# A change to a kernel

A Trainium2 kernel in raw Bass. Each change is traced through the code before it is run; then its result is given, and at the end why.

## The inputs

From the reference program:

~~~python
D_MODEL = 1024
BATCH = 1
SEQ = 1024
DEPTH = 1
DEC_BATCH = 8
DEC_SEQ = 8
PAST_LEN = 2048
PAGE_SIZE = 128
MIX_WIDTH = D_MODEL
DA_WIDTH = MIX_WIDTH // 2
DA_HEAD_DIM = 64
DA_HEADS = DA_WIDTH // (2 * DA_HEAD_DIM)
HG_WIDTH = MIX_WIDTH - DA_WIDTH
HG_EXPAND = 128
HG_HEADS = HG_WIDTH // HG_EXPAND
HG_DV = HG_WIDTH // HG_HEADS
HG_CHUNK = 64
Q_BLOCK = 128
N_GROUPS = 4
EXPERTS_PER_GROUP = 4
N_EXPERTS = N_GROUPS * EXPERTS_PER_GROUP
TOP_K_INNER = 2
EXPERT_FF = D_MODEL // 4
IN_COLS = 3 * DA_WIDTH + 4 * HG_WIDTH
EPS = 1e-6
NEG_INF = -1e30
kernel_name = "hymba_diffattn_hgrn2_hiermoe_step"
~~~

The reference program's inputs, by name, type and shape:

~~~text
x_prompt: float32 [1, 1024, 1024]
x_sample: float32 [8, 8, 1024]
cache_k: float32 [1, 160, 128, 4, 128]
cache_v: float32 [1, 160, 128, 4, 128]
state_hgrn: float32 [1, 8, 4, 128, 128]
page_table: int32 [8, 16]
norm1_w: float32 [1, 1024]
w_in: float32 [1, 1024, 3584]
q_norm_w: float32 [1, 64]
k_norm_w: float32 [1, 64]
lambda_q1: float32 [1, 64]
lambda_k1: float32 [1, 64]
lambda_q2: float32 [1, 64]
lambda_k2: float32 [1, 64]
subln_w: float32 [1, 128]
hg_lb: float32 [2, 512]
hg_norm_w: float32 [1, 128]
w_out: float32 [1, 1024, 1024]
norm2_w: float32 [1, 1024]
w_router_grp: float32 [1, 1024, 4]
b_router_grp: float32 [1, 4]
w_router_exp: float32 [1, 1024, 16]
b_router_exp: float32 [1, 16]
w_gate: float32 [1, 16, 1024, 256]
w_up: float32 [1, 16, 1024, 256]
w_down: float32 [1, 16, 256, 1024]
~~~

## The kernel

This version passes the check below. Parts that the changes do not touch are left out, as marked.

~~~python
from contextlib import ExitStack
import concourse.bass as bass
from concourse import mybir
F32 = mybir.dt.float32
F32R = mybir.dt.float32r
I32 = mybir.dt.int32
U8 = mybir.dt.uint8
ALU = mybir.AluOpType
ACT = mybir.ActivationFunctionType
AX = mybir.AxisListType
D = 1024
KD = D // 128
SEQ = 1024
NT = SEQ // 128
DB, DS = 8, 8
NS = DB * DS
TOK = SEQ + NS
TILES = NT + 1
GROUPS = [(0, 384), (384, 384), (768, 320)]
HEADS = 4
# ... lines 21 to 29 left out
LEVELS = 7
# ... lines 31 to 38 left out
class Steps:
    def __init__(self, eng, sem):
        self.eng, self.sem, self.n, self.turn, self.per = eng, sem, 0, 0, 0
# ... lines 42 to 44 left out
    def wait(self):
        self.eng.wait_ge(self.sem, self.turn * self.per + self.n)
    def begin(self, turn, per):
        self.turn, self.per, self.start = turn, per, self.n
    def end(self, turns):
        assert self.n - self.start == self.per, (self.n - self.start, self.per)
        self.n = self.start + turns * self.per
        self.turn, self.per = 0, 0
# ... lines 53 to 56 left out
def build(nc, a, out):
    with ExitStack() as ctx:
        m = Named()
        sb = lambda n, s, dt=F32: ctx.enter_context(nc.sbuf_tensor(n, s, dt))
        m.ident = sb("ident", [128, 128])
        m.ones = sb("ones", [128, 128])
        m.halves = sb("halves", [128, 128])
        m.causal = sb("causal", [128, 128])
        m.eps = sb("eps", [128, 1])
# ... lines 66 to 74 left out
        m.mixT = sb("mixT", [128, KD, TOK])
        m.qbd = sb("qbd", [128, HEADS, DB, 32])
        m.kS = sb("kS", [128, HEADS, NS])
        m.hn_rows = nc.dram_tensor("hn_rows", (TOK, D), F32, kind="Internal").ap()
        m.slot_rows = nc.dram_tensor("slot_rows", (SLOTS * 128, 1), F32, kind="Internal").ap()
        m.expert_rows = nc.dram_tensor("expert_rows", (SLOTS * 128, D), F32, kind="Internal").ap()
        m.zT = nc.dram_tensor("zT", (3, HEADS, 128, TOK), F32, kind="Internal").ap()
        m.zi = nc.dram_tensor("zi", (HEADS, TOK, 128), F32, kind="Internal").ap()
        m.ps = ctx.enter_context(nc.psum_tensor("ps", [128, 8, 512], F32))
        m.z_stored, m.v_stored = (ctx.enter_context(nc.semaphore(n)) for n in ("z_stored", "v_stored"))
        with ExitStack() as early:
            m.xh = early.enter_context(nc.sbuf_tensor("xh", [128, KD, TOK], F32R))
            m.xl = early.enter_context(nc.sbuf_tensor("xl", [128, KD, TOK], F32R))
# ... lines 88 to 92 left out
        with ExitStack() as late:
            m.xT = late.enter_context(nc.sbuf_tensor("xT", [128, KD, TOK], F32))
# ... lines 95 to 107 left out
    sb = lambda n, s, dt=F32: ctx.enter_context(nc.sbuf_tensor(n, s, dt))
    made = []
    def sem(n):
        made.append(ctx.enter_context(nc.semaphore(n)))
        return made[-1]
    sem.made = made
# ... lines 114 to 119 left out
def norm_phase(nc, a, m):
    with ExitStack() as ctx:
        sb, sem = scope(nc, ctx)
# ... lines 123 to 160 left out
        def _(pool):
            step = Steps(pool, pool_step)
            for t, v in ((m.ident, 0.0), (m.ones, 1.0 / 128), (m.halves, 0.0), (m.causal, 0.0), (m.eps, EPS)):
# ... lines 164 to 172 left out
            step(pool.memset(m.halves[0:64, 0:64], 1.0 / 64))
            step.wait()
            step(pool.memset(m.halves[64:128, 64:128], 1.0 / 64))
            step.wait()
            pool.sem_inc(split, 2)
            def rest(t, u, n):
                pool.wait_ge(rounded, t + 1)
                tok = bass.ds(t * 128, n)
                pool.tensor_tensor(m.xl[:, :, tok], xt[:, u, :, 0:n], m.xh[:, :, tok], ALU.subtract).then_inc(split, 1)
            with pool.Fori(0, NT // 2) as j:
# ... lines 183 to 188 left out
        def _(sp):
            def load(t, u, free):
                if free is not None:
                    sp.wait_ge(xs_ready, free)
                n = 128 if not isinstance(t, int) or t < NT else NS
# ... lines 194 to 197 left out
            with nc.allow_non_contiguous_dma("small weight vectors"):
                for dst, src in SMALL:
                    sp.dma_start(dst, src).then_inc(w_in, 16)
            with sp.Fori(1, NT // 2) as j:
# ... lines 202 to 205 left out
        def _(act):
            step = Steps(act, act_step)
            def scale_tile(t, u, n, turn):
                act.wait_ge(x_in[u], turn * 16 + 16)
                step(act.activation(junk[0:n, :], xb[0:n, u, :], ACT.Square, accum_out=ss[0:n, u:u + 1]))
                step.wait()
                step(act.activation(rs[0:n, u:u + 1], ss[0:n, u:u + 1], ACT.Ln, scale=1.0 / D, bias=m.eps[0:n, :]))
                step.wait()
                step(act.activation(rs[0:n, u:u + 1], rs[0:n, u:u + 1], ACT.Exp, scale=-0.5))
                step.wait()
                if not isinstance(t, int) or t >= 2:
# ... lines 217 to 222 left out
            with act.Fori(1, NT // 2) as j:
                step.begin(j - 1, 6)
                for u in range(2):
                    scale_tile(j * 2 + u, u, 128, j)
                step.end(NT // 2 - 1)
            scale_tile(NT, 0, NS, NT // 2)
            act.wait_ge(small, 1)
            act.activation(dots[:, :], dots[:, :], ACT.Exp).then_inc(small_exp, 1)
            act.activation(hb[:, :, :], hb[:, :, :], ACT.Exp).then_inc(small_exp, 1)
        @block.tensor
        def _(pe):
            pe.wait_ge(pool_step, POOL_ALL)
            def transpose_tile(t, u, n):
                pe.wait_ge(xs_ready, t + 1)
                for b in range(2):
                    if not isinstance(t, int) or t >= 2:
# ... lines 239 to 246 left out
            with pe.Fori(1, NT // 2) as j:
# ... lines 248 to 251 left out
        def _(dve):
# ... lines 253 to 261 left out
            step(dve.tensor_reduce(dots[:, :], prod[:, :, :], AX.X, ALU.add))
# ... lines 263 to 266 left out
            def evacuate(t, u, n):
# ... lines 268 to 274 left out
                dve.tensor_copy(m.xh[:, :, bass.ds(t * 128, n)], xt[:, u, :, 0:n]).then_inc(rounded, 1)
            with dve.Fori(0, NT // 2) as j:
# ... lines 277 to 290 left out
def proj_phase(nc, a, out, m):
# ... lines 292 to 295 left out
    with ExitStack() as ctx:
        sb, sem = scope(nc, ctx)
# ... lines 298 to 314 left out
        def _(sp):
            with sp.Fori(0, HEADS) as t:
                for n in range(NC):
                    sp.wait_ge(w_ready, t * NC + n + 1)
                    sp.sem_inc(sp_gate, 1)
                    sp.dma_start(w[:, n, :, :], w_in_d[:, :, bass.ds(t * 128 + FIRST[n], 128)]).then_inc(w_in[n], 16)
                    if n == 1:
                        sp.wait_ge(wv_ready, t + 1)
                        sp.sem_inc(sp_gate, 1)
                        for j, c in enumerate(FIRST_V):
                            sp.dma_start(wv[:, :, j * 128:j * 128 + 128], w_in_d[:, :, bass.ds(t * 128 + c, 128)]).then_inc(wv_in, 16)
        @block.gpsimd
        def _(pool):
# ... lines 328 to 333 left out
            with pool.Fori(0, HEADS) as t:
# ... lines 335 to 339 left out
                pool.dma_start(m.zi[t, SEQ:TOK, :], vs[0:NS, NT, 128:256]).then_inc(v_stored, 16)
# ... lines 341 to 343 left out
        def _(pe):
            def project(t, n):
# ... lines 346 to 348 left out
                for k in range(KD):
                    for i, (left, right) in enumerate(((wh, m.xh), (wh, m.xl), (wl, m.xh))):
                        for g, (c0, w0) in enumerate(GROUPS):
                            ins = pe.matmul(m.ps[:, 3 * u + g, 0:w0], left[:, u, k, :], right[:, k, c0:c0 + w0],
                                            start=(k == 0 and i == 0), stop=(k == KD - 1 and i == 2))
                ins.then_inc(z_done, 1)
            def project_v(t, j):
                pe.wait_ge(v_read, t * TILES + j + (2 if j == 0 else 1))
                for k in range(KD):
                    for i, (left, right) in enumerate(((m.xh, wvh), (m.xh, wvl), (m.xl, wvh))):
                        ins = pe.matmul(m.ps[0:rows(j), 6 + j % 2, 0:256], left[:, k, cols(j)], right[:, k, :],
# ... lines 360 to 363 left out
            with pe.Fori(0, HEADS) as t:
# ... lines 365 to 370 left out
        def _(act):
# ... lines 372 to 375 left out
            def read(t, n):
                act.wait_ge(z_done, t * NC + n + 3)
                for g, (c0, w0) in enumerate(GROUPS):
                    dst = m.mixT[:, bass.ds(t + HEADS * n, 1), c0:c0 + w0].squeeze(1)
                    ins = act.activation(dst, m.ps[:, 3 * n + g, 0:w0], ACT.Copy)
                ins.then_inc(z_read, 1)
            act.sem_inc(z_read, 2)
            with act.Fori(0, HEADS) as t:
# ... lines 384 to 391 left out
        def _(dve):
# ... lines 393 to 398 left out
            with dve.Fori(0, HEADS) as t:
# ... lines 400 to 407 left out
def attention_phase(nc, a, out, m):
# ... lines 409 to 411 left out
    with ExitStack() as ctx:
        sb, sem = scope(nc, ctx)
        sq, sk, rq, rk, qT, kT = (sb(f"a_{n}", [128, TOK]) for n in ("sq", "sk", "rq", "rk", "qT", "kT"))
# ... lines 415 to 419 left out
        oT = sb("a_oT", [128, SEQ])
        so = sb("a_so", [128, SEQ])
        ro = sb("a_ro", [128, SEQ])
# ... lines 423 to 427 left out
        zs = sb("a_zs", [128, TOK])
# ... lines 429 to 438 left out
        q_ready, k_ready = sem("a_q_ready"), sem("a_k_ready")
# ... lines 440 to 442 left out
        scored, max_ready, exp_done = sem("a_scored"), sem("a_max_ready"), sem("a_exp_done")
        a_ready, at_done, at_ready, av_done = sem("a_a_ready"), sem("a_at_done"), sem("a_at_ready"), sem("a_av_done")
        o_squared, o_meaned, o_read, ro_ready = (sem(n) for n in ("a_o_squared", "a_o_meaned", "a_o_read", "a_ro_ready"))
        head_done = sem("a_head_done")
# ... lines 447 to 451 left out
        def _(sp):
# ... lines 453 to 456 left out
            with sp.Fori(0, HEADS) as h:
                def load_w(n):
                    sp.wait_ge(w_ready, h * NZ + n + 1)
                    sp.sem_inc(sp_gate, 1)
                    sp.dma_start(w[:, :, :], w_in_d[:, :, bass.ds(h * 128 + FIRST[n], 128)]).then_inc(w_in, 16)
                load_w(0)
                sp.wait_ge(o_squared, h + 1)
# ... lines 464 to 472 left out
        def _(pool):
# ... lines 474 to 477 left out
            with pool.Fori(0, HEADS) as h:
                pool.wait_ge(q_ready, h + 1)
                for mm in range(2):
                    o = m.qbd[64 * mm:64 * mm + 64, h, :, 8 * mm:8 * mm + 8]
                    i = qT[64 * mm:64 * mm + 64, SEQ:TOK].rearrange("p (b t) -> p b t", b=DB)
# ... lines 483 to 485 left out
                pool.tensor_copy(m.kS[:, h, :], kT[:, SEQ:TOK]).then_inc(saved, 1)
# ... lines 487 to 494 left out
        def _(pe):
            def mean(n, s, banks):
                for (c0, w0), b in zip(GROUPS, banks):
                    last = pe.matmul(m.ps[:, b, 0:w0], m.halves[:, :], s[:, c0:c0 + w0], start=True, stop=True)
                last.then_inc(meaned[n], 1)
            pe.sem_inc(at_done, 1)
            with pe.Fori(0, HEADS) as h:
                pe.wait_ge(o_read, h + 1)
# ... lines 503 to 511 left out
                def project(q):
# ... lines 513 to 516 left out
                    for k in range(KD):
                        for j, (left, right) in enumerate(((wh, m.xh), (wh, m.xl), (wl, m.xh))):
                            ins = pe.matmul(m.ps[:, 7, 0:w0], left[:, n % 2, k, :], right[:, k, c0:c0 + w0],
                                            start=(k == 0 and j == 0), stop=(k == KD - 1 and j == 2))
                    ins.then_inc(z_done, 1)
                def score(i):
                    L = (i + 1) * 128
                    for mm in range(2):
                        if i:
                            pe.wait_ge(exp_done, h * 16 + 2 * i - 1 + mm)
# ... lines 527 to 554 left out
                pe.wait_ge(o_squared, h + 1 + 1)
                for g in range(2):
                    last = pe.matmul(m.ps[:, g, :], m.ones[:, :], so[:, g * 512:g * 512 + 512], start=True, stop=True)
                last.then_inc(o_meaned, 1)
        @block.scalar
        def _(act):
            step = Steps(act, act_step)
            act.sem_inc(o_read, 1)
            act.sem_inc(o_squared, 1)
            act.sem_inc(z_read, 1)
            load_ln_exp(nc, act)
            with act.Fori(0, HEADS) as h:
                step.begin(h, 2)
                for n, s in enumerate((sq, sk)):
                    z = m.mixT[:, bass.ds(h + HEADS * n, 1), :].squeeze(1)
                    act.activation(s[:, :], z, ACT.Square).then_inc(squared[n], 1)
                for n, (rr, banks) in enumerate(((rq, (0, 1, 2)), (rk, (3, 4, 5)))):
                    act.wait_ge(meaned[n], h + 1)
                    for (c0, w0), b in zip(GROUPS, banks):
                        last = act.activation(rr[:, c0:c0 + w0], m.ps[:, b, 0:w0], ACT.Ln, bias=m.eps[:, :])
                    last.then_inc(ms_read[n], 1)
                    act.wait_ge(ms_read[n], h + 1)
                    act.activation(rr[:, :], rr[:, :], ACT.Exp, scale=-0.5).then_inc(r_ready[n], 1)
# ... lines 578 to 586 left out
                def read_o(g):
                    act.wait_ge(av_done, h * NT + 4 * g + 4)
                    step(act.activation(oT[:, g * 512:g * 512 + 512], m.ps[:, 6, :], ACT.Copy))
                    return act.activation(so[:, g * 512:g * 512 + 512], m.ps[:, 6, :], ACT.Square)
                round_w(0)
                def exps(i):
                    L = (i + 1) * 128
                    for mm in range(2):
                        act.wait_ge(max_ready, h * 16 + 2 * i + mm + 1)
                        act.activation(P[:, mm, 0:L], flat[:, 1024 * mm:1024 * mm + L], ACT.Exp,
                                       bias=nmx[:, mm:mm + 1], accum_out=l[:, mm:mm + 1]).then_inc(exp_done, 1)
                exps(0)
                for i in range(NT):
# ... lines 600 to 609 left out
                    if i == 3:
                        act.wait_ge(head_done, h + 1)
                        read_o(0).then_inc(half_read, 1)
                read_o(1).then_inc(o_squared, 1)
                read_unit(UNITS - 1)
                act.wait_ge(o_meaned, h + 1)
                for g in range(2):
                    last = act.activation(ro[:, g * 512:g * 512 + 512], m.ps[:, g, :], ACT.Ln, bias=m.eps[:, :])
                last.then_inc(o_read, 1)
                act.wait_ge(o_read, h + 1 + 1)
                act.activation(ro[:, :], ro[:, :], ACT.Exp, scale=-0.5).then_inc(ro_ready, 1)
                step.end(HEADS)
        @block.vector
        def _(dve):
            step = Steps(dve, dve_step)
            dve.sem_inc(head_done, 1)
            dve.sem_inc(w_ready, 1)
            with dve.Fori(0, HEADS) as h:
                step.begin(h, 42)
                dve.wait_ge(r_ready[0], h + 1)
                dve.wait_ge(saved, h * 3 + 1)
                zq, zk = (m.mixT[:, bass.ds(h + HEADS * n, 1), :].squeeze(1) for n in range(2))
                dve.scalar_tensor_tensor(qT[:, :], zq, m.qw[:, :], rq[:, :], ALU.mult, ALU.mult).then_inc(q_ready, 1)
# ... lines 633 to 639 left out
                def maxes(i):
                    L = (i + 1) * 128
                    for mm in range(2):
# ... lines 643 to 646 left out
                        dve.tensor_reduce(nmx[:, mm:mm + 1], flat[:, 1024 * mm:1024 * mm + L], AX.X, ALU.max,
# ... lines 648 to 653 left out
                for i in range(NT):
                    L = (i + 1) * 128
                    dve.wait_ge(exp_done, h * 16 + 2 * i + 2)
# ... lines 657 to 668 left out
                        rest_of_w(1 + i // 2)
                dve.wait_ge(ro_ready, h + 1)
                dve.scalar_tensor_tensor(m.mixT[:, h, 0:SEQ], oT[:, :], m.subw[:, :], ro[:, :],
# ... lines 672 to 677 stand in the diff
    PLACE = {"q": 0, "f": 1, "g": 2}
    with ExitStack() as ctx:
        sb, sem = scope(nc, ctx)
        z = {n: sb(f"h_z{n}", [128, TOK]) for n in ORDER}
        si = sb("h_si", [128, 128], I32)
        ti = sb("h_ti", [128, 128], I32)
        xi = sb("h_xi", [128, 128], I32)
        sh = sb("h_sh", [128, 128], I32)
        gt = sb("h_gt", [128, 128], I32)
# ... lines 687 to 696 stand in the diff
        eB = sb("h_eB", [128, NT + DB])
        S = sb("h_S", [128, NT + 1, 128])
        Ss = sb("h_Ss", [128, DB, 128])
        Sn = sb("h_Sn", [128, DB, 128])
        vblk = sb("h_vblk", [NS, DB, 128])
        z_in = {n: sem(f"h_z_in_{n}") for n in ORDER}
        v_in = sem("h_v_in")
        vblk_ready = sem("h_vblk_ready")
        sig = {n: sem(f"h_sigmoid_{n}") for n in ("f", "q", "g")}
        s_in, stored = sem("h_s_in"), sem("h_stored")
        f_ready, lf_ready, b_ready, q_ready, g_ready = (sem(f"h_{n}_ready") for n in ("f", "lf", "b", "q", "g"))
        sub_done, exp_done, x_ready, level_done, level_read = (sem(f"h_{n}") for n in (
            "sub_done", "exp_done", "x_ready", "level_done", "level_read"))
        kd_sub, kd_exp, eb_ready, ke_ready, qe_ready = (sem(f"h_{n}") for n in (
            "kd_sub", "kd_exp", "eb_ready", "ke_ready", "qe_ready"))
        ket_done, ket_ready, u_done, us_done, s_ready = (sem(f"h_{n}") for n in (
            "ket_done", "ket_ready", "u_done", "us_done", "s_ready"))
        at_zero, o_done, o_squared, o_meaned, o_read, ro_ready, head_done = (sem(f"h_{n}") for n in (
# ... lines 715 to 725 stand in the diff
            x = t[:, 0:wd].rearrange("p (n two c) -> p n two c", two=2, c=c)
            n = wd // (2 * c)
            return x[:, :, 0, :], x[:, :, 1, :], x[:, :, 0, c - 1:c].to_broadcast([128, n, c])
        @block.sync
        def _(sp):
            state = a.state_hgrn[0, :, :, :, :].rearrange("b h k v -> h k b v")
# ... lines 732 to 751 stand in the diff
            for s in old_sems:
                pool.sem_clear(s)
            pool.iota(si[:, :], [[0, 128]], base=0, channel_multiplier=1).then_inc(iota_done, 1)
            pool.iota(ti[:, :], [[1, 128]], base=0, channel_multiplier=0).then_inc(iota_done, 1)
            pool.memset(S[:, 0, :], 0.0).then_inc(iota_done, 1)
            pool.memset(keep[:, :], 1.0).then_inc(iota_done, 1)
# ... lines 758 to 783 stand in the diff
            with pe.Fori(0, HEADS) as h:
                pe.wait_ge(o_read, h + 1)
                pe.wait_ge(ke_ready, h + 1)
                for t in range(TILES):
                    last = pe.transpose(flat[0:rows(t), (3072 + t * 128 if t < NT else 2560):(3200 + t * 128 if t < NT else 2688)],
                                        kd[:, cols(t)], m.ident[:, :])
# ... lines 790 to 793 left out
                    last = pe.matmul(flat[:, 3072 + t * 128:3200 + t * 128], ket[:, t, :], v[:, t, :], start=True, stop=True)
                last.then_inc(u_done, 1)
                for lv in range(NL):
# ... lines 797 to 803 stand in the diff
                    if lv >= 2:
                        pe.wait_ge(level_read, h * NL + lv - 1)
                    for t in range(NT):
                        last = pe.matmul(flat[:, 1024 * u + t * 128:1024 * u + t * 128 + 128],
                                         left[:, cols(t)], right[:, cols(t)], start=True, stop=True)
                    if lv in SL:
                        last = pe.matmul(m.ps[0:NS, 4 + u, 0:NS], left[:, cols(NT)], right[:, cols(NT)], start=True, stop=True)
                    last.then_inc(level_done, 1)
                pe.wait_ge(level_read, h * NL + NL)
                pe.wait_ge(vblk_ready, h + 1)
                for n in range(2):
                    last = pe.matmul(m.ps[:, 4 + n, :], ket[0:NS, NT, :],
                                     vblk[:, 4 * n:4 * n + 4, :].rearrange("p b e -> p (b e)"), start=True, stop=True)
# ... lines 817 to 822 stand in the diff
                    pe.matmul(o, v[:, t, :], AT[:, t, :], start=False, stop=True)
                for n in range(DB):
                    pe.matmul(m.ps[:, 2, n * DS:n * DS + DS], Ss[:, n, :], qe[:, SEQ + n * DS:SEQ + n * DS + DS],
# ... lines 826 to 829 left out
                pe.wait_ge(o_squared, h + 1)
                for o, s0, n0 in ((3 * 512, 0, 512), (6 * 512, 512, 512), (7 * 512, 1024, NS)):
                    last = pe.matmul(flat[:, o:o + n0], m.ones[:, :], so[:, s0:s0 + n0], start=True, stop=True)
                last.then_inc(o_meaned, 1)
        @block.scalar
        def _(act):
# ... lines 836 to 852 stand in the diff
                act.activation(eB[:, NT:NT + DB].unsqueeze(2), bs, ACT.Exp)
# ... lines 854 to 875 stand in the diff
            dve.wait_ge(iota_done, 6)
            setup(dve.tensor_tensor(xi[:, :], si[:, :], ti[:, :], ALU.bitwise_xor))
            setup(dve.tensor_tensor(gt[:, :], ti[:, :], si[:, :], ALU.is_gt))
            setup(dve.tensor_tensor(mask[:, LEVELS, :], ti[:, :], si[:, :], ALU.is_equal))
# ... lines 880 to 884 left out
            for lv in range(LEVELS):
                setup(dve.tensor_scalar(sh[:, :], xi[:, :], lv, None, ALU.logical_shift_right))
                setup.wait()
                setup(dve.scalar_tensor_tensor(mask[:, lv, :], sh[:, :], 1, gt[:, :], ALU.is_equal, ALU.mult))
# ... lines 889 to 904 stand in the diff
                for c0, c1, c in ((0, SEQ, 128), (SEQ, TOK, DS)):
                    bv = b[:, c0:c1].rearrange("p (n c) -> p n c", c=c)
# ... lines 907 to 917 stand in the diff
                    dve.wait_ge(level_done, h * NL + lv + 1)
                    if lv:
                        dve.wait_ge(level_read, h * NL + lv)
# ... lines 921 to 924 left out
                        last = dve.copy_predicated(AT[:, 4 * g2:4 * g2 + 4, :], mk,
                                                   m.ps[:, 2 * u + g2, :].rearrange("p (t n) -> p t n", t=4))
# ... lines 927 to 948 stand in the diff
                for t in range(NT):
                    ins = dve.scalar_tensor_tensor(S[:, t + 1, :], S[:, t, :], eB[:, t:t + 1],
                                                   flat[:, 3072 + t * 128:3200 + t * 128], ALU.mult, ALU.add)
                    step(ins)
                    step.wait()
# ... lines 954 to 961 stand in the diff
                    step(dve.scalar_tensor_tensor(Sn[:, n, :], Ss[:, n, :], eB[:, NT + n:NT + n + 1],
# ... lines 963 to 974 stand in the diff
        sb, sem = scope(nc, ctx)
        pt = sb("d_pt", [1, DB * PAGES], I32)
# ... lines 977 to 1001 left out
        so = sb("d_so", [128, HEADS, NS])
        ro = sb("d_ro", [128, HEADS, NS])
# ... lines 1004 to 1009 left out
        qb_ready, scored, max_ready, exp_done, c_ready = (sem(f"d_{n}") for n in (
            "qb_ready", "scored", "max_ready", "exp_done", "c_ready"))
        pt_done, pt_ready, new_done, new_read = (sem(f"d_{n}") for n in ("pt_done", "pt_ready", "new_done", "new_read"))
        av_done, acc_ready, picked, o_ready = (sem(f"d_{n}") for n in ("av_done", "acc_ready", "picked", "o_ready"))
        o_squared, o_meaned, o_read, ro_ready = (sem(f"d_{n}") for n in ("o_squared", "o_meaned", "o_read", "ro_ready"))
# ... lines 1015 to 1022 left out
        def requests(eng, unit):
            unit(0, 0, None)
            with eng.Fori(0, DB // 2 - 1) as i:
# ... lines 1026 to 1029 left out
        def _(sp):
            sp.dma_start(pt[:, :], a.page_table.rearrange("(o b) n -> o (b n)", o=1)).then_inc(pt_in, 16)
            sp.wait_ge(pt_in, 16)
            def page_numbers(b, g):
                _, pages = nc.values_load_multi_w_load_instructions(
                    pt[0:1, bass.ds(b * PAGES + g * PG, PG)], engines=[mybir.EngineType.SP], min_val=0,
# ... lines 1036 to 1062 left out
            with sp.Fori(1, DB // 2) as i:
# ... lines 1064 to 1077 left out
        def _(pe):
# ... lines 1079 to 1093 left out
            def transpose_map(b, u, g):
                if g:
                    pe.wait_ge(pt_ready, b * NPG + g)
                else:
                    pe.wait_ge(exp_done, b + 1)
# ... lines 1099 to 1118 left out
            def unit(b, u, i):
                last = isinstance(b, int) and b == DB - 1
                pe.wait_ge(qb_ready, b + 1)
                if i is not None:
                    pe.wait_ge(exp_done, b)
# ... lines 1124 to 1159 left out
            pe.wait_ge(exp_done, DB)
# ... lines 1161 to 1166 left out
            pe.wait_ge(o_squared, 1)
            pe.matmul(m.ps[:, 0, 0:HEADS * NS], m.ones[:, :], so[:, :, :].rearrange("p h t -> p (h t)"),
                      start=True, stop=True).then_inc(o_meaned, 1)
        @block.scalar
        def _(act):
# ... lines 1172 to 1179 left out
            def unit(b, u, i):
# ... lines 1181 to 1185 left out
                act.activation(P[:, u, 0:KEYS], flat[:, 0:KEYS], ACT.Exp, bias=nmx[:, :], accum_out=l[:, 0:1])
                act.activation(P[:, u, KEYS:KEYS + DS], sN[:, :], ACT.Exp, bias=nmx[:, :],
                               accum_out=l[:, 1:2]).then_inc(exp_done, 1)
                if not (isinstance(b, int) and b == DB - 1):
# ... lines 1190 to 1195 left out
            act.activation(so[:, :, :], oS[:, :, :], ACT.Square).then_inc(o_squared, 1)
            act.wait_ge(o_meaned, 1)
            mean = m.ps[:, 0, 0:HEADS * NS].rearrange("p (h t) -> p h t", h=HEADS)
            act.activation(ro[:, :, :], mean, ACT.Ln, bias=m.eps[:, :]).then_inc(o_read, 1)
            act.wait_ge(o_read, 1)
            act.activation(ro[:, :, :], ro[:, :, :], ACT.Exp, scale=-0.5).then_inc(ro_ready, 1)
        @block.vector
        def _(dve):
# ... lines 1204 to 1218 left out
            def queries(b, u):
                dve.tensor_copy(kb[:, u, :, :], m.kS[:, :, bass.ds(b * DS, DS)])
                dve.tensor_copy(qb[:, u, :, :], m.qbd[:, :, bass.ds(b, 1), :].squeeze(2)).then_inc(qb_ready, 1)
# ... lines 1222 to 1230 left out
            def unit(b, u, i):
                last = isinstance(b, int) and b == DB - 1
# ... lines 1233 to 1245 left out
                step(dve.tensor_reduce(mx[:, 0:1], flat[:, 0:KEYS], AX.X, ALU.max))
                step(dve.tensor_reduce(mx[:, 1:2], sN[:, :], AX.X, ALU.max))
                step.wait()
                dve.tensor_reduce(nmx[:, :], mx[:, :], AX.X, ALU.max, negate=True).then_inc(max_ready, 1)
# ... lines 1250 to 1254 left out
                dve.wait_ge(exp_done, b + 1)
# ... lines 1256 to 1263 left out
            def place(b):
                dve.wait_ge(picked, b + 1)
                dve.tensor_copy(oS[:, :, bass.ds(b * DS, DS)], OT.rearrange("p (h t) -> p h t", h=HEADS)).then_inc(o_ready, 1)
# ... lines 1267 to 1269 left out
            with dve.Fori(0, DB // 2 - 1) as i:
                step.begin(i, 10)
                unit(i * 2 + 1, 1, i)
                unit(i * 2 + 2, 0, i)
                step.end(DB // 2 - 1)
# ... lines 1275 to 1281 left out
            dve.scalar_tensor_tensor(m.mixT[:, 0:HEADS, SEQ:TOK], oS[:, :, :], m.subw[:, :], ro[:, :, :],
                                     ALU.mult, ALU.mult)
def mix_phase(nc, a, m):
    NR = NG + NE
    with ExitStack() as ctx:
        sb, sem = scope(nc, ctx)
# ... lines 1288 to 1300 left out
        before = sb("m_before", [128, 128])
# ... lines 1302 to 1316 left out
        mixed, h_ready, squared, hs_ready, transposed, evacuated, routed, logits = (sem(f"m_{n}") for n in (
            "mixed", "h_ready", "squared", "hs_ready", "transposed", "evacuated", "routed", "logits"))
        act_step, dve_step, pool_step = sem("m_act_step"), sem("m_dve_step"), sem("m_pool_step")
        shifted, exp_done, v_diff, exp2_done = (sem(f"m_{n}") for n in ("shifted", "exp_done", "v_diff", "exp2_done"))
# ... lines 1321 to 1356 left out
        def _(pool):
# ... lines 1358 to 1377 left out
            for p in (m.pos1, m.pos2):
                for t in range(TILES):
                    n = rows(t)
                    pool.indirect_dma_start(m.slot_rows, bass.IndirectOffsetOnAxis(ap=p[0:n, t:t + 1], axis=0),
# ... lines 1382 to 1385 left out
        def _(pe):
            def project(t):
                u, n = t % 2, rows(t)
                for b in range(2):
# ... lines 1390 to 1393 left out
                    for k in range(KD):
                        ins = pe.matmul(m.ps[0:n, 2 * u + b, :], m.mixT[:, k, cols(t)], wo[:, k, b * 512:b * 512 + 512],
                                        start=(k == 0), stop=(k == KD - 1))
                    ins.then_inc(mixed, 1)
# ... lines 1398 to 1433 left out
        def _(act):
            load_ln_exp(nc, act)
            step = Steps(act, act_step)
            for t in range(TILES):
# ... lines 1438 to 1442 left out
                step(act.activation(hs[0:n, u, :], m.Y[0:n, t, :], ACT.Square, accum_out=ss[0:n, u:u + 1]))
                step.wait()
                step(act.activation(ss[0:n, u:u + 1], ss[0:n, u:u + 1], ACT.Ln, scale=1.0 / D, bias=m.eps[0:n, :]))
                step.wait()
                step(act.activation(ss[0:n, u:u + 1], ss[0:n, u:u + 1], ACT.Exp, scale=-0.5))
# ... lines 1448 to 1450 left out
            act.activation(t4[:, :, :], t4[:, :, :], ACT.Exp).then_inc(exp_done, 1)
            act.wait_ge(v_diff, 1)
            act.activation(w2[:, :], w2[:, :], ACT.Exp).then_inc(exp2_done, 1)
        @block.vector
        def _(dve):
            step = Steps(dve, dve_step)
            def add_x(t):
                u, n = t % 2, rows(t)
                dve.wait_ge(x_in[u], (t // 2 + 1) * 16)
                for b in range(2):
                    dve.wait_ge(mixed, 2 * t + b + 1)
# ... lines 1462 to 1483 left out
            def first_max(oh, x, mx):
                do(dve.tensor_reduce(mx[:, :], x, AX.X, ALU.max))
                do(dve.tensor_tensor(oh[:, :, :], x, wide(mx), ALU.is_equal))
                do(dve.tensor_tensor(oh[:, :, :], oh[:, :, :], place[:, :, :], ALU.mult))
                do(dve.tensor_reduce(tm[:, :], oh[:, :, :], AX.X, ALU.max))
# ... lines 1489 to 1493 left out
            dve.wait_ge(exp_done, 1)
            do(dve.tensor_reduce(gz[:, :], t4[:, :, :], AX.X, ALU.add))
# ... lines 1496 to 1498 left out
            do(dve.tensor_reduce(es[:, :, :], t16[:, :, :, :].rearrange("p t g e -> p t e g"), AX.X, ALU.add))
# ... lines 1500 to 1529 left out
            for n, (s, p) in enumerate(((sel1, m.pos1), (sel2, m.pos2))):
                do(dve.tensor_tensor(s[:, :, :], s[:, :, :], pos[:, :, :], ALU.mult))
                do(dve.tensor_reduce(posf[:, n, :], s[:, :, :], AX.X, ALU.add))
# ... lines 1533 to 1537 left out
            do(dve.tensor_reduce(ef[:, :], over[:, :, :], AX.X, ALU.add))
# ... lines 1539 to 1545 left out
def moe_phase(nc, a, out, m):
    FC = FF // 128
    EW = KD * 2 * FF
    with ExitStack() as ctx:
        sb, sem = scope(nc, ctx)
# ... lines 1551 to 1562 left out
        back = m.mixT[:, :, :].rearrange("p k t -> p (k t)")[:, 0:8 * D].rearrange("p (s j d) -> p s j d", s=4, j=TOP)
# ... lines 1564 to 1579 left out
        def _(sp):
# ... lines 1581 to 1587 left out
            def replace(e, r, turn):
                tiles = sp.value_load(m.cum[0:1, bass.ds(e - RING, 1)], min_val=0, max_val=SLOTS)
# ... lines 1590 to 1602 left out
        def _(pool):
            def gather(i, u, turn):
# ... lines 1605 to 1607 left out
                pool.tensor_copy(idx[:, u:u + 1], m.slot_tok[:, bass.ds(i, 1)]).then_inc(idx_ready, 1)
                pool.wait_ge(idx_ready, i + 1)
                pool.sem_inc(pool_gate, 1)
                pool.indirect_dma_start(xg[:, u, :], None, m.hn_rows,
                                        bass.IndirectOffsetOnAxis(ap=idx[:, u:u + 1], axis=0)).then_inc(x_in[u], 16)
# ... lines 1613 to 1619 left out
            for t in range(TILES):
# ... lines 1621 to 1623 left out
                for j, p in enumerate((m.pos1, m.pos2)):
                    pool.indirect_dma_start(back[0:n, s, j, :], None, m.expert_rows,
                                            bass.IndirectOffsetOnAxis(ap=p[0:n, t:t + 1], axis=0)).then_inc(back_in[s], 16)
# ... lines 1627 to 1704 left out
        def _(act):
# ... lines 1706 to 1732 left out
            for t in range(TILES):
                act.wait_ge(added, t + 1)
                dst = out.y_prompt[0, t * 128:t * 128 + 128, :] if t < NT else out.y_sample.rearrange("b t d -> (b t) d")
                act.dma_start(dst, m.Y[0:rows(t), t, :]).then_inc(y_stored, 16)
            act.wait_ge(y_stored, 16 * TILES)
        @block.vector
        def _(dve):
# ... lines 1740 to 1750 left out
            def right(i, u, turn_):
# ... lines 1752 to 1809 left out
~~~

## The check

Each version is built for the chip and then run in the instruction-level simulator with its race detector on. The run must end, and the outputs must be finite and agree with the reference within bounds. A version can fail by a data race, a semaphore race, a deadlock, NaN or inf, wrong values, a read of memory that it has not written, or a refusal by the build. The simulator fills memory that was never written with NaN and refuses most reads of bytes that still belong to an earlier tile.

## Change 1, to the kernel above

~~~diff
--- before.py
+++ after.py
@@ -672,6 +672,7 @@
                                          ALU.mult, ALU.mult).then_inc(head_done, 1)
                 step.end(HEADS)
 def hgrn_phase(nc, a, out, m):
+    RL = 4
     NL = LEVELS + 1
     SL = list(range(SAMPLE_LEVELS)) + [LEVELS]
     ORDER = ("f", "q", "g")
@@ -687,10 +688,10 @@
         mask = sb("h_mask", [128, NL, 128], U8)
         bmask = sb("h_bmask", [NS, DB])
         keep = sb("h_keep", [128, TOK])
-        q, g, f, kk, lf, b, eb, qe, kd, oT, so, ro = (sb(f"h_{n}", [128, TOK]) for n in (
-            "q", "g", "f", "kk", "lf", "b", "eb", "qe", "kd", "oT", "so", "ro"))
-        E = sb("h_E", [128, 2, TOK])
-        X = sb("h_X", [128, 2, TOK])
+        q, f, kk, lf, b, eb, qe, kd, oT, so, ro = (sb(f"h_{n}", [128, TOK]) for n in (
+            "q", "f", "kk", "lf", "b", "eb", "qe", "kd", "oT", "so", "ro"))
+        E = sb("h_E", [128, RL, TOK])
+        X = sb("h_X", [128, RL, TOK])
         AT = sb("h_AT", [128, TILES, 128])
         v = sb("h_v", [128, TILES, 128])
         ket = sb("h_ket", [128, TILES, 128])
@@ -715,11 +716,21 @@
             "at_zero", "o_done", "o_squared", "o_meaned", "o_read", "ro_ready", "head_done"))
         sp_gate = sem("h_sp_gate")
         gate, gate_pool = sem("h_gate"), sem("h_gate_pool")
-        mixed = sem("h_mixed")
         iota_done, setup_step, dve_step = sem("h_iota_done"), sem("h_setup_step"), sem("h_dve_step")
         old_sems, m.old_sems = m.old_sems, sem.made
         block = ctx.enter_context(nc.Block())
         flat = m.ps[:, :, :].rearrange("p b n -> p (b n)")
+        def heads(eng, prepare, head, steps=None, per=0):
+            prepare(0)
+            with eng.Fori(0, HEADS - 1) as h:
+                if steps:
+                    steps.begin(h, per)
+                head(h, lambda: prepare(h + 1))
+                if steps:
+                    steps.end(HEADS - 1)
+            head(HEADS - 1, lambda: None)
+        def gate_of(h):
+            return m.mixT[:, bass.ds(h + HEADS, 1), :].squeeze(1)
         def halves(t, lv):
             c = 1 << lv
             wd = TOK if lv < SAMPLE_LEVELS else SEQ
@@ -732,20 +743,22 @@
             new = out.hgrn_sample[0, :, :, :, :].rearrange("b h k v -> h k b v")
             zi = m.zi[:, 0:SEQ, :].rearrange("h (t p) e -> h p t e", p=128)
             sp.sem_inc(stored, 1)
-            with sp.Fori(0, HEADS) as h:
+            def load_z(h):
                 for n, used in (("f", sig["f"]), ("q", q_ready), ("g", g_ready)):
                     sp.wait_ge(used, h + 1)
                     sp.sem_inc(sp_gate, 1)
                     sp.dma_start(z[n][:, :], m.zT[PLACE[n], h, :, :]).then_inc(z_in[n], 16)
+            def head(h, load_next_z):
                 sp.wait_ge(o_done, h + 1)
                 sp.sem_inc(sp_gate, 1)
                 sp.dma_start(v[:, 0:NT, :], zi[h, :, :, :]).then_inc(v_in, 16)
                 sp.dma_start(v[0:NS, NT, :], m.zi[h, SEQ:TOK, :]).then_inc(v_in, 16)
-                sp.wait_ge(head_done, h + 1)
                 sp.dma_start(Ss[:, :, :], state[h, :, :, :]).then_inc(s_in, 16)
+                load_next_z()
                 sp.wait_ge(s_ready, h * 2 + 2)
                 sp.dma_start(out.hgrn_prompt[0, 0, h, :, :], S[:, NT, :]).then_inc(stored, 16)
                 sp.dma_start(new[h, :, :, :], Sn[:, :, :]).then_inc(stored, 16)
+            heads(sp, load_z, head)
             sp.wait_ge(stored, 32 * HEADS + 1)
         @block.gpsimd
         def _(pool):
@@ -758,26 +771,28 @@
             pool.wait_ge(iota_done, 4)
             pool.memset(keep[:, 0:SEQ].rearrange("p (n c) -> p n c", c=128)[:, :, 0:1], 0.0).then_inc(iota_done, 1)
             pool.memset(keep[:, SEQ:TOK].rearrange("p (n c) -> p n c", c=DS)[:, :, 0:1], 0.0).then_inc(iota_done, 1)
-            with pool.Fori(0, HEADS) as h:
+            def head(h, _):
+                pool.wait_ge(kd_exp, h + 1)
+                pool.tensor_tensor(kd[:, :], kd[:, :], kk[:, :], ALU.mult).then_inc(ke_ready, 1)
                 pool.wait_ge(o_done, h + 1)
                 pool.sem_inc(gate_pool, 1)
                 pool.memset(AT[:, :, :], 0.0).then_inc(at_zero, 1)
-                pool.wait_ge(kd_exp, h + 1)
-                pool.tensor_tensor(kd[:, :], kd[:, :], kk[:, :], ALU.mult).then_inc(ke_ready, 1)
                 pool.wait_ge(q_ready, h + 1 + 1)
-                pool.wait_ge(eb_ready, h + 1)
-                pool.tensor_tensor(qe[:, :], eb[:, :], q[:, :], ALU.mult).then_inc(qe_ready, 1)
                 for lv in range(LEVELS):
-                    u = lv % 2
+                    u = lv % RL
                     pool.wait_ge(exp_done, h * LEVELS + lv + 1)
-                    if lv >= 2:
-                        pool.wait_ge(level_done, h * NL + lv - 1)
+                    if lv >= RL:
+                        pool.wait_ge(level_done, h * NL + lv - RL + 1)
                     ke, _, _ = halves(kk, lv)
                     _, qo, _ = halves(q, lv)
                     ee, eo, _ = halves(E[:, u, :], lv)
                     xe, xo, _ = halves(X[:, u, :], lv)
                     pool.tensor_tensor(xe, ee, ke, ALU.mult)
                     pool.tensor_tensor(xo, eo, qo, ALU.mult).then_inc(x_ready, 1)
+                pool.wait_ge(eb_ready, h + 1)
+                pool.tensor_tensor(qe[:, :], eb[:, :], q[:, :], ALU.mult).then_inc(qe_ready, 1)
+            with pool.Fori(0, HEADS) as h:
+                head(h, None)
         @block.tensor
         def _(pe):
             pe.sem_inc(o_done, 1)
@@ -797,7 +812,7 @@
                     u = lv % 2
                     if lv < LEVELS:
                         pe.wait_ge(x_ready, h * LEVELS + lv + 1)
-                        left = right = X[:, u, :]
+                        left = right = X[:, lv % RL, :]
                     else:
                         left, right = kk, q
                         pe.wait_ge(q_ready, h + 1 + 1)
@@ -817,6 +832,7 @@
                 last.then_inc(us_done, 1)
                 pe.wait_ge(s_ready, h * 2 + 1)
                 pe.wait_ge(s_in, h * 16 + 16)
+                pe.wait_ge(qe_ready, h + 1)
                 for t in range(NT):
                     o = flat[:, t * 128:t * 128 + 128]
                     pe.matmul(o, S[:, t, :], qe[:, cols(t)], start=True, stop=False)
@@ -836,17 +852,19 @@
             OG = ((0, 0, 512), (1, 512, 512), (2, 1024, NS))
             act.sem_inc(o_read, 1)
             act.sem_inc(sig["f"], 1)
-            with act.Fori(0, HEADS) as h:
-                for n in ORDER:
+            def open_gates(h):
+                if not (isinstance(h, int) and h == 0):
+                    act.wait_ge(level_done, h * NL)
+                for n, dst in (("f", f[:, :]), ("q", q[:, :]), ("g", gate_of(h))):
                     act.wait_ge(z_in[n], h * 16 + 16)
-                    if n == "g":
-                        act.wait_ge(mixed, h + 1)
-                    dst = {"f": f, "q": q, "g": g}[n]
-                    act.activation(dst[:, :], z[n][:, :], ACT.Sigmoid).then_inc(sig[n], 1)
+                    act.activation(dst, z[n][:, :], ACT.Sigmoid).then_inc(sig[n], 1)
                 load_ln_exp(nc, act)
                 act.wait_ge(f_ready, h + 1)
                 act.activation(lf[:, :], f[:, :], ACT.Ln).then_inc(lf_ready, 1)
+            def decays(h):
                 act.wait_ge(b_ready, h + 1)
+                if not (isinstance(h, int) and h == 0):
+                    act.wait_ge(qe_ready, h)
                 bp = b[:, 0:SEQ].rearrange("p (n c) -> p n c", c=128)[:, :, 127:128]
                 bs = b[:, SEQ:TOK].rearrange("p (n c) -> p n c", c=DS)[:, :, DS - 1:DS]
                 act.activation(eB[:, 0:NT].unsqueeze(2), bp, ACT.Exp)
@@ -854,22 +872,32 @@
                 act.activation(eb[:, :], b[:, :], ACT.Exp).then_inc(eb_ready, 1)
                 act.wait_ge(kd_sub, h + 1)
                 act.activation(kd[:, :], kd[:, :], ACT.Exp).then_inc(kd_exp, 1)
+            def head(h, last):
                 for lv in range(LEVELS):
                     wd = TOK if lv < SAMPLE_LEVELS else SEQ
                     act.wait_ge(sub_done, h * LEVELS + lv + 1)
-                    act.activation(E[:, lv % 2, 0:wd], E[:, lv % 2, 0:wd], ACT.Exp).then_inc(exp_done, 1)
+                    act.activation(E[:, lv % RL, 0:wd], E[:, lv % RL, 0:wd], ACT.Exp).then_inc(exp_done, 1)
+                if not last:
+                    open_gates(h + 1)
                 act.wait_ge(o_done, h + 1 + 1)
                 act.wait_ge(head_done, h + 1)
                 for bk, s0, n0 in OG:
                     act.activation(oT[:, s0:s0 + n0], m.ps[:, bk, 0:n0], ACT.Copy)
-                    last = act.activation(so[:, s0:s0 + n0], m.ps[:, bk, 0:n0], ACT.Square)
-                last.then_inc(o_squared, 1)
+                    ins = act.activation(so[:, s0:s0 + n0], m.ps[:, bk, 0:n0], ACT.Square)
+                ins.then_inc(o_squared, 1)
+                if not last:
+                    decays(h + 1)
                 act.wait_ge(o_meaned, h + 1)
                 for bk, (_, s0, n0) in zip((3, 6, 7), OG):
-                    last = act.activation(ro[:, s0:s0 + n0], m.ps[:, bk, 0:n0], ACT.Ln, bias=m.eps[:, :])
-                last.then_inc(o_read, 1)
+                    ins = act.activation(ro[:, s0:s0 + n0], m.ps[:, bk, 0:n0], ACT.Ln, bias=m.eps[:, :])
+                ins.then_inc(o_read, 1)
                 act.wait_ge(o_read, h + 1 + 1)
                 act.activation(ro[:, :], ro[:, :], ACT.Exp, scale=-0.5).then_inc(ro_ready, 1)
+            open_gates(0)
+            decays(0)
+            with act.Fori(0, HEADS - 1) as h:
+                head(h, False)
+            head(HEADS - 1, True)
         @block.vector
         def _(dve):
             setup = Steps(dve, setup_step)
@@ -889,16 +917,16 @@
                 setup.wait()
             step = Steps(dve, dve_step)
             dve.sem_inc(head_done, 1)
-            dve.sem_inc(mixed, 1)
             dve.sem_inc(q_ready, 1)
             dve.sem_inc(g_ready, 1)
-            with dve.Fori(0, HEADS) as h:
-                step.begin(h, 18)
+            def prepare(h):
                 dve.wait_ge(sig["f"], h + 1 + 1)
                 step(dve.tensor_scalar(f[:, :], f[:, :], m.lb1[:, bass.ds(h, 1)], m.lb[:, bass.ds(h, 1)], ALU.mult, ALU.add))
                 step.wait()
                 dve.sem_inc(f_ready, 1)
                 step(dve.tensor_scalar(kk[:, :], f[:, :], -1.0, 1.0, ALU.mult, ALU.add))
+                dve.wait_ge(sig["q"], h + 1)
+                dve.tensor_tensor(q[:, :], q[:, :], z["q"][:, :], ALU.mult).then_inc(q_ready, 1)
                 dve.wait_ge(lf_ready, h + 1)
                 dve.tensor_tensor_scan(b[:, :], keep[:, :], lf[:, :], 0.0, ALU.mult, ALU.add).then_inc(b_ready, 1)
                 dve.wait_ge(b_ready, h + 1)
@@ -907,11 +935,14 @@
                     kv = kd[:, c0:c1].rearrange("p (n c) -> p n c", c=c)
                     last = dve.tensor_tensor(kv, bv[:, :, c - 1:c].to_broadcast([128, (c1 - c0) // c, c]), bv, ALU.subtract)
                 last.then_inc(kd_sub, 1)
+                dve.wait_ge(sig["g"], h + 1)
+                dve.tensor_tensor(gate_of(h), gate_of(h), z["g"][:, :], ALU.mult).then_inc(g_ready, 1)
+            def head(h, prepare_next):
                 def subs(lv):
-                    if lv >= 2:
-                        dve.wait_ge(x_ready, h * LEVELS + lv - 1)
+                    if lv >= RL:
+                        dve.wait_ge(x_ready, h * LEVELS + lv - RL + 1)
                     be, bo, br = halves(b, lv)
-                    ee, eo, _ = halves(E[:, lv % 2, :], lv)
+                    ee, eo, _ = halves(E[:, lv % RL, :], lv)
                     dve.tensor_tensor(ee, br, be, ALU.subtract)
                     dve.tensor_tensor(eo, bo, br, ALU.subtract).then_inc(sub_done, 1)
                 def collect(lv):
@@ -927,22 +958,18 @@
                     if lv in SL:
                         last = dve.copy_predicated(AT[0:NS, NT, 0:NS], mask[0:NS, lv, 0:NS], m.ps[0:NS, 4 + u, 0:NS])
                     last.then_inc(level_read, 1)
-                subs(0)
-                subs(1)
-                dve.wait_ge(sig["q"], h + 1)
-                dve.tensor_tensor(q[:, :], q[:, :], z["q"][:, :], ALU.mult).then_inc(q_ready, 1)
+                for lv in range(RL):
+                    subs(lv)
                 dve.wait_ge(v_in, h * 32 + 32)
                 dve.tensor_tensor(vblk[:, :, :], v[0:NS, NT, :].unsqueeze(1).to_broadcast([NS, DB, 128]),
                                   bmask[:, :].unsqueeze(2).to_broadcast([NS, DB, 128]), ALU.mult).then_inc(vblk_ready, 1)
-                dve.wait_ge(sig["g"], h + 1)
-                dve.tensor_tensor(g[:, :], g[:, :], z["g"][:, :], ALU.mult).then_inc(g_ready, 1)
                 dve.wait_ge(ket_done, h + 1)
                 for n in range(2):
                     dve.tensor_copy(ket[:, 4 * n:4 * n + 4, :], m.ps[:, 6 + n, :].rearrange("p (t e) -> p t e", t=4))
                 dve.tensor_copy(ket[0:NS, NT, :], m.ps[0:NS, 5, 0:128]).then_inc(ket_ready, 1)
                 dve.wait_ge(at_zero, h + 1)
                 collect(0)
-                subs(2)
+                subs(RL)
                 dve.wait_ge(eb_ready, h + 1)
                 dve.wait_ge(u_done, h + 1)
                 dve.wait_ge(stored, h * 32 + 1)
@@ -954,8 +981,8 @@
                 dve.sem_inc(s_ready, 1)
                 for lv in range(1, NL):
                     collect(lv)
-                    if lv + 2 < LEVELS:
-                        subs(lv + 2)
+                    if lv + RL < LEVELS:
+                        subs(lv + RL)
                 dve.wait_ge(us_done, h + 1)
                 dve.wait_ge(s_in, h * 16 + 16)
                 for n in range(DB):
@@ -963,12 +990,13 @@
                                                   flat[:, 2048 + n * 128:2176 + n * 128], ALU.mult, ALU.add))
                 step.wait()
                 dve.sem_inc(s_ready, 1)
+                prepare_next()
                 dve.wait_ge(ro_ready, h + 1)
                 dve.scalar_tensor_tensor(oT[:, :], oT[:, :], m.hgw[:, :], ro[:, :], ALU.mult, ALU.mult).then_inc(head_done, 1)
                 dve.wait_ge(head_done, h + 1 + 1)
                 dve.wait_ge(g_ready, h + 1 + 1)
-                dve.tensor_tensor(m.mixT[:, bass.ds(h + HEADS, 1), :].squeeze(1), oT[:, :], g[:, :], ALU.mult).then_inc(mixed, 1)
-                step.end(HEADS)
+                dve.tensor_tensor(gate_of(h), oT[:, :], gate_of(h), ALU.mult)
+            heads(dve, prepare, head, step, 18)
 def decode_phase(nc, a, out, m):
     KEYS = PAGES * PAGE
     with ExitStack() as ctx:
~~~

### Trace

1. The hunks in order.
- `RL = 4` is new.
- The tile `g` goes. `E` and `X` grow from 2 to `RL` slots.
- Semaphore `mixed` goes. `heads` (prologue, loop of 3, peeled last head) and `gate_of` (the mixT band h+4) are added.
- SP: `load_z` becomes the prepare step. The wait on `head_done` before `Ss` goes.
- Pool: the `kd` product moves before `o_done`. The `qe` product moves after the seven levels. Slots become `lv % RL`.
- PE: X slot `lv % RL`, and a new wait on `qe_ready`.
- ACT: `open_gates` and `decays` run one head ahead. The gate is written into mixT.
- DVE: `prepare(h)` holds the f, kk, q, b, kd and g work. Four `subs` run ahead. The mix reads `gate_of(h)`.

2. Space. E and X add 4 × 4352 = 17408 bytes and g frees 4352, so growth is 13056. Printed hgrn tiles: z 3, keep 1, named 11, E 4, X 4 = 23 × 4352 = 100096. AT, v and ket are 13824, S 4608, Ss, Sn and vblk 12288, five integer squares 2560, mask 1024, bmask and eB 96: 134496. The printed outer tiles are mixT 34816, four squares 2048, qbd 4096, kS 1024, eps 4: 41988. Sum 176484. Whether xT (34816) is live is left out; with it the sum is 211300 against about 208 KiB. Lines 66 to 74 are left out too. Nothing printed shows an overflow.

3. Step counts on DVE. `begin(h, 18)` asserts 18. In a loop turn `head` makes 8 S steps and 8 Sn steps, and `prepare_next` makes 2 (f and kk): 18. Before the loop, prepare(0) leaves n = 2. `end(3)` gives n = 56, and the peeled head goes on from there. The counts match.

4. SP trips. Before the loop load_z(0) needs `sig["f"]`, `q_ready`, `g_ready` ≥ 1, each seeded by 1. In head 0, `o_done` ≥ 1 is seeded by PE. Then v, Ss, and load_z(1) needs each ≥ 2: ACT's open_gates(0) and DVE's prepare(0) supply them. Head 3 loads nothing next. `stored` ends at 1 + 128, the final wait's value.

5. Does Ss lose its guard with `head_done` gone? For head 1 its old readers are PE's `Ss[:, n, :]` matmuls and DVE's Sn steps. SP waits `o_done` ≥ 2 and earlier waited `s_ready` ≥ 2, raised after the Sn steps. Both readers are covered.

6. Can the lookahead deadlock? In head 0 ACT does seven exps, then open_gates(1) waits `level_done` ≥ 8. PE reaches that from x_ready and DVE's collects, and none of them needs ACT's later work. z_in for head 1 comes from SP before its `s_ready` wait. DVE after its Sn steps runs prepare(1), which waits sig f ≥ 3 and lf_ready ≥ 2, both in open_gates(1). ACT then waits `o_done` ≥ 2 and `head_done` ≥ 1. PE needs `qe_ready` ≥ 1, which Pool gives after level 6. decays(1) needs b_ready and kd_sub ≥ 2 from prepare(1). DVE then waits ro_ready ≥ 1, which ACT reaches. No cycle appears.

7. E and X with four slots. `subs(4)` waits x_ready ≥ h·7 + 1, the Pool product of level 0: slot 0 is free. `subs(6)` waits h·7 + 3. Pool at lv 4 waits level_done ≥ h·8 + 1, so PE has read slot 0. Across heads, DVE's collect(7) waits level_done = 8(h+1), which follows all x_ready, and Pool waits `o_done`. Rings are guarded.

8. The other tiles written early. kd for head h+1 is written by DVE after `ket_done` h+1, which covers PE and, through ke_ready, Pool. eB is rewritten after b_ready h+2, behind DVE's S and Sn steps with their wait. b is rewritten after DVE's wait on eb_ready. kk is rewritten after level_done of all levels, which follows Pool's x products and PE's level 7. eb is rewritten in decays(h+1) behind `act.wait_ge(qe_ready, h)` with h meaning the next head, thus Pool's qe product of the current one. All of these have a line.

9. q is another one. Who reads q of head 0? Pool's `xo` products, PE's level 7 (`left, right = kk, q`), and Pool's `pool.tensor_tensor(qe[:, :], eb[:, :], q[:, :], ALU.mult).then_inc(qe_ready, 1)`. The last now comes after the level loop. Who writes q for head 1? ACT's `act.activation(dst, z[n][:, :], ACT.Sigmoid)` in open_gates(1), then DVE's product in prepare(1).

10. What orders ACT's write after Pool's qe read? open_gates(1) waits `level_done` ≥ 8. PE's eighth increment follows x_ready ≥ 7 (level 6), `q_ready` and `level_read` ≥ 6. x_ready 7 is raised by the `xo` product before qe, so it says nothing of qe, which is issued next. `level_read` comes from DVE's collects; the printed waits in and around them include level_done, level_read, at_zero, x_ready (at most h·7 + 3), eb_ready, u_done and stored, and none is on `qe_ready`.

11. Might z_in["q"] ≥ 32 carry the order? SP's load_z(1) needs o_done ≥ 1, sig f, q_ready and g_ready ≥ 2, all met before qe of head 0. No. The first waits on `qe_ready` are PE's, after `us_done` and s_in, and ACT's in decays(1), which comes after open_gates(1). Both are behind or beside the write. Before the change qe preceded the x products and ACT opened the next head only after o_done; now neither holds.

12. On the likely timing, Pool may issue x of level 6 once PE has finished level 2 (h·8 + 3), so qe probably ends before level 7 is done. That is speed, not order: engines run independently, and only semaphores order them, as the Trainium skill's architecture overview states. The q read on Pool and the q write on ACT stay unordered at heads 0 to 2. DVE's later write in prepare(1) has the same gap, as its sig["q"] comes from that ACT write.

13. Also the gate band: gate_of(h+1) is written by ACT in open_gates while DVE later writes gate_of(h), another band. DVE's product waits sig["g"], and the final mix waits g_ready ≥ h + 2. After prepare(1) g_ready may already be 3, still at or above 2. PE's new wait on qe_ready ≥ h + 1 covers its read of qe, and Pool's rewrite of qe waits `o_done`.

14. Weighing. Step counts, waits and rings hold, and space shows no overflow in what is printed. The one fault is the unordered pair on `q`, present on every schedule as a missing order though probably harmless to the values. A race detector that follows semaphores should report it at head 0. The forecast is a data race.

Verdict before the run: it fails with a data race (chance of passing: 15 in 100).

### Result

The version failed with a data race.

~~~text
RaceCondition: Single-core race (core 0)
WRITE(h_q) without proper synchronization with prior op READ(h_q) which is Pool instruction #92, but this WRITE is only synchronized with Pool instructions through #91.
Prior Instruction I-2485 :  PL TensorTensor wait:S[h_eb_ready]>=R[Pool_tmp_2426] out=[dt.float32@h_qe_set:[[1088, 128], [1, 1088]]] in=[dt.float32@h_eb_set:[[1088, 128], [1, 1088]], dt.float32@h_q_set:[[1088, 128], [1, 1088]]] op=AluOpType.mult  update:S[h_qe_ready]++1
Current Instruction I-2751 : ACT Activation wait:S[h_z_in_q]>=R[Activation_tmp_2746] out=[dt.float32@h_q_set:[[1088, 128], [1, 1088]]] in=[dt.float32@h_zq_set:[[1088, 128], [1, 1088]], 0, 1, 0] func=ActivationFunctionType.Sigmoid  update:S[h_sigmoid_q]++1
~~~

## Trying a fix

Steps 9 to 12 found this: Pool #92 is the `qe` product that reads `h_q` (I-2485), and I-2751 is the Sigmoid in `open_gates`, synchronized only through #91, the level-6 `xo` product. The ACT write needs `qe_ready` first. One wait there also orders the later DVE write through `sig["q"]`.

~~~diff
--- before.py
+++ after.py
@@ -856,4 +856,5 @@
                 if not (isinstance(h, int) and h == 0):
                     act.wait_ge(level_done, h * NL)
+                    act.wait_ge(qe_ready, h)
                 for n, dst in (("f", f[:, :]), ("q", q[:, :]), ("g", gate_of(h))):
                     act.wait_ge(z_in[n], h * 16 + 16)
~~~

With h meaning the next head, `qe_ready` ≥ h is Pool's product of the current head, so both writers of `q` follow its last reader. No cycle arises: that product needs the seven exps and `eb_ready`, which ACT has already issued, and `level_done` from PE. The next `qe_ready` increment follows later ACT exps, so the wait does not race. No step count or space changes. What remains is a fault hidden behind this one, perhaps in left-out lines. Chance of passing: 88 in 100.

The patched version passed the check.

The pass confirms that the one added wait removes the reported race, and the check finds no second fault or deadlock behind it; the patched version was not run on a chip. It cures the fault. The sigmoid of f also waits for the `qe` product now, though only the write of q needs it, so a wait placed just before that write would keep this overlap. The same wait in `decays` is now redundant.

## Why change 1 failed

The deciding rule is that engines are ordered only by semaphores, as the Trainium skill's architecture overview states. Before the change Pool issued the `qe` product ahead of the level products, so `x_ready` covered it, and ACT opened the next head only after `o_done`. A chip could be harmed: nothing holds ACT back if Pool is late with the `qe` product, and `qe` could then take the next head's sigmoid. How often is not known.

The trace in hindsight. Steps 9 to 12 decided it: they name the reader, the writer and the eighth `level_done`, and these hold. Step 6, which finds no cycle in the lookahead, also holds in the patched version, which ran to the end. Step 2's space total rested on left-out lines; the run got past the build.

To carry over. When a reader is moved behind the increment that used to cover it, or the tile's next writer on another engine is moved earlier, check that the writer waits, directly or through other waits, for an increment raised by that reader or by something ordered after it.
